# A change to a kernel

A Trainium2 kernel in raw Bass. Each change is traced through the code before it is run; then its result is given, and at the end why.

## The inputs

From the reference program:

~~~python
D_MODEL = 1024
BATCH = 1
SEQ = 256
DEPTH = 1
HEAD_DIM = 64
BLK = 128
A_GROUPS = ((128, 1), (512, 4), (2048, 16))
A_HEADS = 4
B_Q_HEADS = 8
B_KV_HEADS = 2
B_WINDOW = 128
C_HEADS = 4
N_BRANCH = 3
NUM_BUCKETS = 32
MAX_DISTANCE = max(w for w, _ in A_GROUPS)
D_FF = 4 * D_MODEL
CONV_WIDTH = 3
EPS = 1e-6
A_WIDTH = A_HEADS * HEAD_DIM
B_WIDTH = B_Q_HEADS * HEAD_DIM
C_WIDTH = C_HEADS * HEAD_DIM
B_GROUP = B_Q_HEADS // B_KV_HEADS
N_A_GROUP_HEADS = len(A_GROUPS) * A_HEADS
N_BIAS_HEADS = N_A_GROUP_HEADS + B_Q_HEADS
A_QKV_COLS = 3 * N_A_GROUP_HEADS * HEAD_DIM
B_Q_COLS = B_WIDTH
B_KV_COLS = 2 * B_KV_HEADS * HEAD_DIM
C_QKV_COLS = 3 * C_WIDTH
GATE_COLS = N_BRANCH * D_MODEL
OFF_B_Q = A_QKV_COLS
OFF_B_KV = OFF_B_Q + B_Q_COLS
OFF_C = OFF_B_KV + B_KV_COLS
OFF_GATE = OFF_C + C_QKV_COLS
IN_COLS = OFF_GATE + GATE_COLS
SCALE = HEAD_DIM ** -0.5
DEPTH_2 = 2
NA_HEADS = 8
GQA_Q_HEADS = 8
GQA_KV_HEADS = 2
GRID_W = 64
NA_WIN_ROWS = 8
NA_WIN_COLS = 16
def setup_inputs(seed=0):
    out = dict(first_inputs(seed))
    for name, value in second_inputs(seed + 1).items():
        if name != "x":
            out[name + "_2"] = value
    return out
def setup_inputs(seed=0):
    import zlib
    import numpy as np
    out = dict(_drawn_inputs(seed))
    spreads = {}
    factors = {'sinks': 4.972,
     'conv_b': 3.249,
     'norm_mix_2': 8.0,
     'gate_bias_2': 8.0,
     'qk_norm_2': 8.0,
     'na_rpb_2': 6.713,
     'swa_sink_2': 8.0,
     'norm_ffn_2': 8.0}
    for name, (base, spread) in spreads.items():
        noise = np.random.default_rng([zlib.crc32(name.encode()), seed]).standard_normal(out[name].shape)
        drawn = base * np.exp(spread * noise) if base else spread * noise
        out[name] = __import__('jax').numpy.asarray(drawn.astype(out[name].dtype))
    for name, factor in factors.items():
        out[name] = (out[name] * factor).astype(out[name].dtype)
    return out
~~~

## The kernel

This version passes the check below. Parts that the changes do not touch are left out, as marked.

~~~python
from contextlib import ExitStack, contextmanager
from itertools import product as product_of, zip_longest
import numpy as np
import concourse.bass as bass
from concourse import mybir
F32 = mybir.dt.float32
F32R = mybir.dt.float32r
BF16 = mybir.dt.bfloat16
U32 = mybir.dt.uint32
ACT = mybir.ActivationFunctionType
ALU = mybir.AluOpType
AX = mybir.AxisListType
P = 128
D = 1024
S = 256
TT = S // P
KC = D // P
HD = 64
# ... lines 19 to 22 left out
GC = 256
GW = KC * GC
HW = GW // 2
HC = KC // 2
SLOTS = 3
IN_QKV, IN_GATE, BR, WO = 15, 12, 4, 4
# ... lines 29 to 33 left out
G_FF = G_WO + WO
G_LAYER = G_FF + FF_BLOCKS + FF_BLOCKS // 2
L_PROJ, L_GATE, L_PQ = 9, 8, 8
LG_GATE = L_PROJ
LG_BR = LG_GATE + L_GATE
LG_WO = LG_BR + BR
LG_PQ = LG_WO + WO
# ... lines 41 to 44 left out
F_HALF, L_HALF = 2 * G_FF, 2 * G_LAYER
# ... lines 46 to 50 left out
BANDS_PART = (A_H * A_G + B_H) * S // BANDS_PARTS
# ... lines 52 to 62 left out
PH = 8
NKEY = 128
# ... lines 65 to 77 left out
KEYED = PH + 3
C_ID, C_BM, C_NB, C_NA, C_SW, C_COS, C_SIN, C_IOTA, C_END = np.cumsum(
# ... lines 80 to 82 left out
Q_G, Q_BG, Q_SK, Q_QKN, Q_GF, Q_KEYS, Q_END = np.cumsum(
# ... lines 84 to 89 left out
        self.eng, self.sem, self.base, self.n = eng, sem, 0, 0
# ... lines 91 to 105 left out
        before = self.base + self.n
# ... lines 107 to 113 left out
def build(nc, x_in, wstream, consts, bands, par1, par2, rpb, experts, out):
    ctx = ExitStack()
    with ctx:
        def sb(name, shape, dt=F32):
            return ctx.enter_context(nc.sbuf_tensor(name, shape, dt))
        def sem(name):
            return ctx.enter_context(nc.semaphore(name))
        X = sb("x", [P, TT, D])
        HN = sb("h_norm", [P, TT, D])
        FH, FL = sb("feat_hi", [P, KC, S], F32R), sb("feat_lo", [P, KC, S], F32R)
# ... lines 124 to 126 left out
        CONST = sb("consts", [P, C_END])
        PAR = sb("params", [P, max(P_END, Q_END)])
# ... lines 129 to 134 left out
        ps = ctx.enter_context(nc.psum_tensor("ps", [P, 8 * 512], F32))
# ... lines 136 to 144 left out
        ident = CONST[:, C_ID:C_ID + P]
        before = CONST[:, C_BM:C_BM + S]
# ... lines 147 to 151 left out
        LG = (LG0, work[:, w0:w0 + 2056])
# ... lines 153 to 178 left out
        pqT, c0 = carve(arena, 0, 3 * 2, S)
        SC, c0 = carve(arena, c0, KEYED, 2, NKEY)
# ... lines 181 to 202 left out
        def bank(b, n=1):
            return ps[:, b * 512:(b + n) * 512]
# ... lines 205 to 209 left out
        half_done, squares1 = sem("half_done"), sem("squares1")
# ... lines 211 to 215 left out
        lproj_taken = sem("layer_proj_taken")
        merged = sem("merged")
        wo_taken = sem("wo_taken")
# ... lines 219 to 221 left out
        x_ready = sem("x_ready")
# ... lines 223 to 233 left out
        sq_early, var_early = sem("squares_early"), sem("variance_early")
        sc_done, sc_ready = sem("sc_done"), sem("sc_ready")
        topd_ready, texp_ready, routed, gates_ready = sem("topd_ready"), sem("texp_ready"), sem("routed"), sem("gates_ready")
        g_landed = [sem(f"g_landed{i}") for i in range(RING)]
        slot_used = [sem(f"slot_used{i}") for i in range(RING)]
        dots_ready, gelu_ready, w_ready, diag_ready = sem("dots_ready"), sem("gelu_ready"), sem("w_ready"), sem("diag_ready")
# ... lines 240 to 245 stand in the diff
                self.sq = sem(name + "_squares")
                self.var = sem(name + "_var")
                self.std = sem(name + "_std")
                self.rstd = sem(name + "_rstd")
                self.hn = sem(name + "_normed")
                self.xp = sem(name + "_transposed")
                self.hi = sem(name + "_hi")
                self.hT = sem(name + "_hT")
        n_attn, n_post, n_ffn, n_fpost = Norm("n_attn"), Norm("n_post"), Norm("n_ffn"), Norm("n_fpost")
        n_mix, n_peer = Norm("n_mix"), Norm("n_peer")
        def root_table(col):
            nc.scalar.activation(SMALL[:, col:col + 1], ident[:, 0:1], ACT.Sqrt)
# ... lines 258 to 263 left out
        def norm_act(act, nm, src, l, ready=None, between=None, rows=False, first=0, one=None):
            for t in range(TT):
                if t and between:
                    between()
                if ready is not None:
                    act.wait_ge(x_ready, ready + t + 1)
# ... lines 270 to 272 left out
            ins.then_inc(nm.sq, 1)
            act.wait_ge(nm.var, l + 1)
            nc.scalar.activation(std, ssq, ACT.Sqrt).then_inc(nm.std, 1)
            if rows:
                act.wait_ge(nm.rstd, l + 1)
                nc.scalar.activation(HN[:, 1, :], X[:, 1, :], ACT.Copy, scale=rstd[:, 1:2]).then_inc(nm.hn, 1)
        def norm_dve_rstd(dve, nm, l, split=None):
            if split is not None:
                dve.wait_ge(sq_early, split)
                nc.vector.tensor_scalar(ssq_early, ssq_early, 1.0 / D, EPS, ALU.mult, ALU.add).then_inc(var_early, TT)
                dve.wait_ge(var_early, split)
            dve.wait_ge(nm.sq, l + 1)
            if split is not None:
                nc.vector.scalar_tensor_tensor(out=ssq, in0=ssq, scalar=1.0 / D, in1=ssq_early, op0=ALU.mult, op1=ALU.add).then_inc(nm.var, 1)
            else:
                nc.vector.tensor_scalar(ssq, ssq, 1.0 / D, EPS, ALU.mult, ALU.add).then_inc(nm.var, 1)
            dve.wait_ge(nm.std, l + 1)
            nc.vector.reciprocal(rstd, std).then_inc(nm.rstd, 1)
            dve.wait_ge(nm.rstd, l + 1)
        def norm_dve_pre(dve, nm, l, gain_fm, gain_tok, first=None, at=0, split=None):
            norm_dve_rstd(dve, nm, l, split)
            if gain_tok is None:
                nc.vector.tensor_scalar(HN[:, 0, :], X[:, 0, :], rstd[:, 0:1], None, ALU.mult).then_inc(nm.hn, 1)
            else:
                for t in range(TT):
                    nc.vector.scalar_tensor_tensor(out=HN[:, t, :], in0=X[:, t, :], scalar=rstd[:, t:t + 1],
                                                   in1=gain_tok, op0=ALU.mult, op1=ALU.mult).then_inc(nm.hn, 1)
            if first is not None:
                split_lo(dve, first, at)
            for b in range(4):
                dve.wait_ge(nm.hi, 4 * l + b + 1)
# ... lines 304 to 309 left out
                ins.then_inc(nm.hT, 1)
# ... lines 311 to 313 left out
        def norm_act_hi(act, nm, l, gain_fm, first=None, at=0):
            if first is not None:
                split_hi(act, first, at)
            for b in range(4):
                act.wait_ge(nm.xp, 4 * l + b + 1)
# ... lines 319 to 323 left out
                ins.then_inc(nm.hi, 1)
# ... lines 325 to 327 left out
        def keep_warm(pe, turns, b=4):
            with pe.Fori(0, turns):
                for _ in range(4):
                    nc.tensor.matmul(bank(b), ZERO[:, 0:P], ZERO[:, :], start=True, stop=True)
        def norm_pe(pe, nm, l):
            pe.wait_ge(nm.hn, l * TT + TT)
            for b in range(4):
                for c in (2 * b, 2 * b + 1):
                    for t in range(TT):
                        ins = nc.tensor.transpose(ps[:, c * S + t * P:c * S + (t + 1) * P],
                                                  HN[:, t, c * P:(c + 1) * P], ident)
                ins.then_inc(nm.xp, 1)
        def norm_dve_post(dve, ch, nm, gained, split=None):
            norm_dve_rstd(dve, nm, 0, split)
            ch.sync()
# ... lines 343 to 348 stand in the diff
            return X[:, t, :]
        YG = PT.rearrange("p k n -> p (k n)")[:, 0:TT * D].rearrange("p (t d) -> p t d", t=TT)
        def unnormed(t):
            return Y[:, t, :]
        def ff_result(t):
            return ps[:, t * D:(t + 1) * D]
        def held(n):
            q = (n - L_HALF) % L_HALVES - 2 * LG_PQ
            return q - PQ_HELD[0] if n >= L_HALF and q in PQ_HELD else None
        def raw(n):
            return W[:, n % SLOTS, :] if held(n) is None else HELD[:, held(n), :]
        def split_hi(act, n, at=0):
            per = 0 if isinstance(at, int) else at.landed
            base = 0 if isinstance(at, int) else at.halves
            if held(n) is None:
                late = HELD_TURNS if n > L_HALF + 2 * LG_PQ + PQ_HELD[-1] else 0
                act.wait_ge(w_landed[n % SLOTS], per + 16 * (n // SLOTS + 1 - late))
            else:
                act.wait_ge(held_landed[held(n)], at.layer * 16 + 16)
            if n >= SLOTS:
                act.wait_ge(half_done, base + n - SLOTS + 1)
            nc.scalar.activation(WH[:, n % SLOTS, :], raw(n), ACT.Copy).then_inc(w_hi, 1)
        def split_lo(dve, n, at=0):
            base = 0 if isinstance(at, int) else at.halves
            dve.wait_ge(w_hi, base + n + 1)
            nc.vector.tensor_tensor(WL[:, n % SLOTS, :], raw(n), WH[:, n % SLOTS, :], ALU.subtract).then_inc(w_lo, 1)
        def split_pe(pe, n, at=0):
            base = 0 if isinstance(at, int) else at.halves
            pe.wait_ge(w_lo, base + n + 1)
            return WH[:, n % SLOTS, :], WL[:, n % SLOTS, :]
# ... lines 379 to 381 left out
        def product(out, stat, mov, start, stop):
            nc.tensor.matmul(out, stat[0], mov[0], start=start, stop=False)
            nc.tensor.matmul(out, stat[0], mov[1], start=False, stop=False)
            return nc.tensor.matmul(out, stat[1], mov[0], start=False, stop=stop)
        def cols(pair, at, n):
            return tuple(x[:, at:at + n] for x in pair)
        def feat(c, at, n):
            return FH[:, c, at:at + n], FL[:, c, at:at + n]
        def group_fm(pe, g, b, at=0, parts=(range(KC),), also=None, done=0):
            for h in range(2):
# ... lines 392 to 400 left out
                ins.then_inc(half_done, 1)
        def half_fm(pe, n, b, h, at=0):
# ... lines 403 to 405 left out
            ins.then_inc(half_done, 1)
        def half_tok(pe, n, b, h, at=0, also=None):
# ... lines 408 to 416 left out
            ins.then_inc(half_done, 1)
        def group_tok(pe, g, b, at=0, also=None):
# ... lines 419 to 443 left out
        def turns_of(b):
# ... lines 445 to 451 left out
            for side in product_of((0, HD), repeat=4):
                first = [x for x in places if side[x[1] // 512] == x[0]]
                turns = [t for t in (first, [x for x in places if side[x[1] // 512] != x[0]]) if t]
                halves = [[[x for x in t if x[0] == p] for p in (0, HD)] for t in turns]
# ... lines 456 to 476 left out
        def transposed_dve(dve, A, fill, count, dst, l, fills=None):
# ... lines 478 to 494 left out
        def logits_dve(dve, ch, A, b, l=0):
# ... lines 496 to 498 left out
            src, dst, bias = b.ps, b.L[:, :, 0:b.width], b.bias
            if len(bias.shape) == 3 and bias.shape[1] != b.n:
                src = ps[:, 0:b.n * b.width].rearrange("p (n w) -> p n w", n=bias.shape[1])
                dst = LG[b.turn][:, 0:b.n * b.width].rearrange("p (n w) -> p n w", n=bias.shape[1])
# ... lines 503 to 517 left out
        def heads_dve(dve, ch, A, b, l=0):
            n = b.values
            dve.wait_ge(A.pTr, l * A.fills + n + 1)
            dst, src = O[:, b.q, b.col:b.col + b.n * HD], bank(4 + n % 2)[:, 0:b.n * HD]
# ... lines 522 to 555 left out
        def heads_parts(eng, A, fill, l, fills):
            for f in fills:
# ... lines 558 to 562 left out
                else:
                    eng.wait_ge(heads_hi, l * 4 + (0 if A is AT1 else 4) + f + 1)
                    nc.vector.tensor_tensor(two(FL, f), src, two(FH, f), ALU.subtract).then_inc(A.pTt, 1)
# ... lines 566 to 578 left out
        def early_branch_pe(pe, A, b, g0, chunks, l=0, at=0):
# ... lines 580 to 586 left out
        def branches_pe(pe, A, fill, g0, parts, l=0, at=0):
# ... lines 588 to 595 left out
        def merge_act(act, A, fill, g0, l=0, at=0):
# ... lines 597 to 600 left out
            act.wait_ge(half_done, (0 if isinstance(at, int) else at.halves) + last + 1)
            for g in range(BR):
# ... lines 603 to 605 left out
                nc.scalar.activation(two(FH, g), two(MT, g), ACT.Copy).then_inc(mt_hi, 1)
        def merge_dve(dve, ch, A, fill, g0, n_br, gates, l=0, at=0):
# ... lines 608 to 610 left out
            def merge(g):
                base = 0 if isinstance(at, int) else at.halves
                dve.wait_ge(half_done, base + 2 * (g0 + g) + 2)
                b = 3 * (g % 2)
                dst = two(MT, g)
# ... lines 616 to 629 left out
            def lower(g):
                dve.wait_ge(mt_hi, done + g + 1)
                nc.vector.tensor_tensor(two(FL, g), two(MT, g), two(FH, g), ALU.subtract).then_inc(mt_lo, 1)
            for g in range(BR):
                split_lo(dve, 2 * (g0 + g) + SLOTS, at)
                if g < BR - 1:
                    split_lo(dve, 2 * (g0 + g) + 1 + SLOTS, at)
                else:
                    for e in range(BR - 1):
                        lower(e)
                merge(g)
# ... lines 641 to 661 stand in the diff
        PARTS1 = range(0, 2), range(2, 6), range(6, 8)
        PARTS2 = range(0, 4), range(4, 8)
        batches1 = []
        def add1(**kw):
            batches1.append(Batch(len(batches1), sum(b.fills for b in batches1), **kw))
        def half(tile3, c, h, sl):
            return tile3[HD * h:HD * (h + 1), c, sl]
# ... lines 669 to 695 left out
        def turned(b):
# ... lines 697 to 711 left out
        for kind in range(2):
            for q in range(TT):
                rows = []
                for h in range(NQ):
                    if kind == 0:
                        c, k, part = h // 2, 4 + h // 2, h % 2
                        vals = [va[:, t, h * HD:(h + 1) * HD] for t in range(TT)]
                    else:
                        c, k, part = 8 + h % 4, 12, h // 4
# ... lines 721 to 815 left out
        def _(pe):
# ... lines 817 to 860 left out
            def down(n, at, gated, last):
                for j in range(2):
# ... lines 863 to 868 left out
                    ins.then_inc(half_done, 1)
            for j in range(2):
                group_fm(pe, G_FF + j, 6 + j, also=(lambda c: c % 2 or pe.wait_ge(n_ffn.hT, c // 2 + 1)) if j == 0 else None)
# ... lines 872 to 881 left out
            for l in range(LAYERS):
# ... lines 883 to 886 left out
                for what in order2:
                    if what == "G":
                        if g >= 2:
                            pe.wait_ge(lproj_taken, l * N2 + g - 1)
                        (group_tok if g < L_PROJ else group_fm)(pe, G_LAYER + g, 6 + g % 2, at, also=(
                            lambda c: c % 2 or pe.wait_ge(n_mix.hT, l * 4 + c // 2 + 1)) if g == 0 else None)
                        g += 1
                    elif what[0] == "Q":
                        part = what[1]
                        h0, h1 = QK_PARTS[part]
                        pe.wait_ge(qk_ready, l * 3 + 2 * part + 1)
                        transposes_pe(pe, AT2, qk_fill[part], [QK[:, t, c * P:(c + 1) * P] for c in range(h0 // 2, h1 // 2) for t in range(TT)],
                                      l, what[2])
                    elif what[0] == "S":
                        part = what[1].at // TT
                        pe.wait_ge(lpT_taken, l * L_FILLS + qk_fill[part] + QK_FILLS[part])
                        scores_pe(pe, AT2, what[1], l)
                    elif what[0] == "T":
                        pe.wait_ge(lproj_taken, l * N2 + L_PROJ)
# ... lines 906 to 913 left out
                wo_pe(pe, (lproj_taken, l * N2 + L_PROJ + L_GATE), G_LAYER + LG_WO, l, at, turned=n_peer)
                def key_scores(h):
                    pe.wait_ge(lproj_taken, l * N2 + L_PROJ + L_GATE + h + 1)
                    if h >= 2:
                        pe.wait_ge(sc_ready, l * PH + h - 1)
                    for t in range(TT):
                        for s in range(2):
                            ins = nc.tensor.matmul(ps[:, (4 + h % 2) * 512 + (t * 2 + s) * NKEY:(4 + h % 2) * 512 + (t * 2 + s + 1) * NKEY],
# ... lines 922 to 950 stand in the diff
                ins.then_inc(sc_done, 1)
                for j in range(1, PQ_FIRST):
                    pq_free(j)
                    group_fm(pe, G_LAYER + LG_PQ + j, pq_bank(j), at)
                    if j == 1:
                        pe.wait_ge(first_taken, l * 2 + 2)
                        key_scores(1)
                def slot(t, use, r):
                    pe.wait_ge(diag_ready, use * RING + r + 1)
                    for h in range(2):
                        ins = nc.tensor.matmul(bank(2 * t + h), DIAG[:, r, :], ring[:, r, D + h * 512:D + (h + 1) * 512],
# ... lines 962 to 990 left out
        def _(act):
            act.dma_start(X[:, 1, :], x_in[P:S, :]).then_inc(x1_loaded, 16)
            act.dma_start(PAR[:, 0:P_POST], par1[:, 0:P_POST]).then_inc(gains1_loaded, 16)
# ... lines 994 to 996 left out
            nc.scalar.activation(junk[:, 0, :], X[:, 0, :], ACT.Square, accum_out=ssq[:, 0:1]).then_inc(n_attn.sq, 1)
# ... lines 998 to 1001 left out
            nc.scalar.activation(HN[:, 1, :], X[:, 1, :], ACT.Copy, scale=rstd[:, 1:2]).then_inc(n_attn.hn, 1)
            act.wait_ge(gains1_loaded, 16)
            norm_act_hi(act, n_attn, 0, PAR[:, P_G1:P_G1 + KC], first=0)
            def load1(g):
                if 1 <= g < 1 + BANDS_PARTS:
                    part = slice((g - 1) * BANDS_PART, g * BANDS_PART)
                    act.dma_start(bias_all[:, part], bands[:, part]).then_inc(bias_loaded, 16)
                elif g == 9:
                    act.dma_start(CONST[:, C_BM:C_END], consts[:, C_BM:C_END]).then_inc(const_loaded, 16)
                elif g == 10:
                    act.dma_start(PAR[:, P_POST:P_END], par1[:, P_POST:P_END]).then_inc(par1_loaded, 16)
            def take1(g):
                act.wait_ge(half_done, 2 * g + 2)
# ... lines 1015 to 1099 left out
            act.wait_ge(half_done, L_HALF)
            norm_act(act, n_fpost, ff_result, 0, between=lambda: act.wait_ge(ff_gained, 1), one=ff_squared)
            act.wait_ge(na_stored, LAYERS * 2 * NQ * 16)
            for l in range(LAYERS):
                at = At(l, L_HALVES, HELD_TURNS)
                def load():
                    act.dma_start(PAR[:, 0:Q_SK], par2[l, :, 0:Q_SK]).then_inc(gains2_loaded, 16)
                    act.dma_start(PAR[:, Q_SK:Q_END], par2[l, :, Q_SK:Q_END]).then_inc(par2_loaded, 16)
# ... lines 1108 to 1112 left out
                def take2(g):
                    act.wait_ge(half_done, at.halves + L_HALF + 2 * g + 2)
# ... lines 1115 to 1126 left out
                    ins.then_inc(lproj_taken, 1)
                    for part, last in enumerate((3, 6)):
                        h0, h1 = QK_PARTS[part]
                        if g == last:
                            act.wait_ge(lproj_taken, l * N2 + last + 1)
                            nc.scalar.activation(qksq[part], QK[:, :, h0 * HD:h1 * HD], ACT.Square).then_inc(qksq_ready, 1)
                        elif g == last + 1:
                            act.wait_ge(qkvar_ready, l * 2 + part + 1)
                            nc.scalar.activation(hrstd[part], hssq[part], ACT.Sqrt).then_inc(qkstd_ready, 1)
                g, due = 0, []
                for what in order2:
                    if what == "G":
# ... lines 1139 to 1141 left out
                        split_hi(act, L_HALF + 2 * g + 1 + SLOTS, at)
# ... lines 1143 to 1145 left out
                        due += [(what[1], 0), (what[1], 1)]
                    elif what[0] == "O":
                        heads_parts(nc.scalar, AT2, what[1].fill + what[1].copies, l, range(EARLY))
                gates_act(2 * KC, (lproj_taken, l * N2 + L_PROJ + L_GATE))
                merge_act(act, AT2, fill_o2, G_LAYER + LG_BR, l, at)
                wo_halves = at.halves + L_HALF + 2 * LG_WO
                for n in range(2 * WO - 2):
# ... lines 1153 to 1165 stand in the diff
                    nc.scalar.activation(topv, topv, ACT.Exp, scale=rstd[:, t:t + 1], bias=topneg, accum_out=esum).then_inc(texp_ready, 1)
                def take_scores(h):
                    act.wait_ge(sc_done, l * PH + h + 1)
                    for t in range(TT):
                        ins = nc.scalar.activation(SC[:, h if t else PH + h % 3, :, :].rearrange("p s n -> p (s n)"),
                                                   bank(4 + h % 2)[:, t * 2 * NKEY:(t + 1) * 2 * NKEY], ACT.Copy)
                    ins.then_inc(sc_ready, 1)
                def take_query(j):
                    act.wait_ge(half_done, at.halves + L_HALF + 2 * (LG_PQ + j) + 2)
                    nc.scalar.activation(pqT[:, 2 * (j % 3):2 * (j % 3) + 2, :], bank(pq_bank(j)).rearrange("p (t n) -> p t n", t=TT),
                                         ACT.Copy).then_inc(lproj_taken, 1)
# ... lines 1177 to 1197 stand in the diff
                take_query(1)
                take_scores(1)
                hi_query(SLOTS + 3)
                act.wait_ge(n_peer.rstd, l + 1)
                gate_exp(0, 0)
                hi_query(SLOTS + 4)
                take_query(2)
                hi_query(SLOTS + 5)
                def step_act(t, k, b, mixed=None):
                    act.wait_ge(gates_ready, l * ROUTES + k + 1)
                    for c in range(PASSES):
                        for r in range(RING):
# ... lines 1210 to 1216 left out
                            nc.scalar.activation(DIAG[:, r, :], ident, ACT.Copy, scale=gw8[:, r:r + 1]).then_inc(diag_ready, 1)
# ... lines 1218 to 1236 left out
        def _(dve):
            ch = Chain(dve, dve_step)
            dve.wait_ge(x1_loaded, 16)
            nc.vector.tensor_tensor_reduce(junk[:, 1, :], X[:, 1, :], X[:, 1, :], 1.0, 0.0, ALU.mult, ALU.add, ssq[:, 1:2]).then_inc(squares1, 1)
# ... lines 1241 to 1317 left out
            with ch.loop(FF_BLOCKS // 2 - 1, 4) as i:
# ... lines 1319 to 1328 left out
                for j in range(2):
                    dve.wait_ge(half_done, at.halves + F_HALF + 9 + j)
                    ff_parts_dve(i * 2 + 2 + j, j)
            dve.wait_ge(half_done, L_HALF)
            nc.vector.tensor_tensor(Y[:, 1, :], ff_result(1), PAR[:, P_FPOST:P_FPOST + D], ALU.mult).then_inc(ff_gained, 1)
# ... lines 1334 to 1339 left out
            for l in range(LAYERS):
                dve.wait_ge(x_ready, l * 3 + 2 * TT)
# ... lines 1342 to 1347 left out
                def los(g):
                    for n in range(2 * g + SLOTS, min(2 * g + SLOTS + 2, L_HALVES)):
                        split_lo(dve, L_HALF + n, at)
                def heads_var(part):
                    dve.wait_ge(qksq_ready, l * 2 + part + 1)
                    ch.link(nc.vector.tensor_reduce(hssq[part], qksq[part].rearrange("p t (h d) -> p (t h) d", d=HD), AX.X, ALU.add))
                    nc.vector.tensor_scalar(hssq[part], hssq[part], 1.0 / HD, EPS, ALU.mult, ALU.add).then_inc(qkvar_ready, 1)
                def heads_normed(part):
                    h0, h1 = QK_PARTS[part]
                    n = h1 - h0
                    dve.wait_ge(qkstd_ready, l * 2 + part + 1)
# ... lines 1359 to 1364 left out
                for what in order2:
# ... lines 1366 to 1385 left out
                        transposed_dve(dve, AT2, qk_fill[what[1]], h1 - h0, qkT[:, h0 // 2:h1 // 2, :].rearrange("p c n -> p (c n)"), l, what[2])
                    elif what[0] == "T":
                        probs_dve(dve, ch, AT2, what[1], what[2], l)
                    elif what[0] == "O":
                        heads_parts(nc.vector, AT2, what[1].fill + what[1].copies, l, range(EARLY))
                    elif what[0] == "V":
# ... lines 1392 to 1419 stand in the diff
                        at = PH + k % 3 if k < PH else k - PH
                        scores = SC[:, at:at + 1, :, :]
                    else:
                        scores = SC[:, bass.ds(k - PH, 1), :, :]
                    def ranked(j):
                        vals, best, where = scores[:, 0, j, :] if isinstance(k, int) else keys[:, j, :], sv[:, j, :], si[:, j, :]
# ... lines 1426 to 1436 left out
                def paired(rc, k, b, t, gates_free=None):
# ... lines 1438 to 1450 left out
                    def split():
                        rc.sync()
                        nc.vector.tensor_scalar(topneg, topv[:, 0:1], rstd[:, t:t + 1], -1.0, ALU.mult, ALU.mult).then_inc(topd_ready, 1)
# ... lines 1454 to 1463 left out
                    def rows():
# ... lines 1465 to 1470 left out
                        nc.vector.tensor_scalar(EIDX[:, b, :], eF[:, 0, :], lbase, None, ALU.add).then_inc(routed, 1)
                    def gates():
# ... lines 1473 to 1476 left out
                        nc.vector.tensor_scalar(GWT[:, b, :], topv, ersum, None, ALU.mult).then_inc(gates_ready, 1)
                    return sums, first, second, split, matched, taken, rows, gates
                def lo_query(q):
                    if q < 2 * L_PQ:
                        split_lo(dve, L_HALF + 2 * LG_PQ + q, at)
# ... lines 1482 to 1488 left out
                def pick_rows(at, keys_n, shift, out0, free=None):
# ... lines 1490 to 1497 left out
                    for j, eq3 in eqs:
                        rc.step(nc.vector.tensor_tensor(eq3, eq3, view(siF[:, j, :], [0, n], [1, keys_n]), ALU.mult))
                    rc.sync()
                    for j, eq3 in eqs:
                        rc.step(nc.vector.tensor_reduce(eF[:, j, 0:n], eq3, AX.X, ALU.add))
                    rc.sync()
                    if free:
                        dve.wait_ge(*free)
                    return nc.vector.scalar_tensor_tensor(out=EIDX[:, 0, at + out0:at + n], in0=eF[:, 0, out0:n], scalar=float(NKEY),
                                                          in1=eF[:, 1, out0:n], op0=ALU.mult, op1=ALU.add)
                wait_alone(dve, first_taken, l * 2 + 1, dve_passed)
# ... lines 1509 to 1529 stand in the diff
                dve.wait_ge(n_peer.rstd, l + 1)
                rc.sync()
                high0()
                high1()
                rc.link(nc.vector.tensor_tensor(cand.rearrange("p (a b) -> p a b", a=TOPK), view(sv[:, 0, :], [1, TOPK], [0, TOPK]),
                                                view(sv[:, 1, :], [0, TOPK], [1, TOPK]), ALU.add))
                rc.link(nc.vector.match_replace(cand, topv[:, 0:HALF], cand, LOWEST))
                lo_query(5)
                rc.link(nc.vector.max(topv[:, HALF:TOPK], cand))
                rc.link(nc.vector.max_index(sel[:, 0, HALF:TOPK], topv[:, HALF:TOPK], cand))
                nc.vector.tensor_scalar(topneg, topv[:, 0:1], rstd[:, 0:1], -1.0, ALU.mult, ALU.mult).then_inc(topd_ready, 1)
# ... lines 1541 to 1543 left out
                nc.vector.tensor_scalar(GWT[:, 0, :], topv, ersum, None, ALU.mult).then_inc(gates_ready, 1)
                wait_alone(dve, sc_ready, l * PH + 2, dve_passed)
# ... lines 1546 to 1549 left out
                def step_dve(t, k, b, uses, mixed=None):
                    rc = Chain(dve, route_step)
                    pairs = paired(rc, k + 1, 1 - b, min((k + 1) // PH, TT - 1) if isinstance(k, int) else t, l * PICKED + k * TOPK + 1)
                    for c in range(PASSES):
                        use = uses + c
                        if c:
                            if t == 0:
                                wait_alone(dve, sc_ready, l * PH + min(k + 3, PH), dve_passed)
                            halves = keyed(rc, k + 2)
                        for r in range(RING):
                            dve.wait_ge(g_landed[r], use * 16 + 16)
                            nc.vector.tensor_tensor_reduce(ring[:, r, 0:D], HN[:, t, :], ring[:, r, 0:D], 1.0, 0.0,
                                                           ALU.mult, ALU.add, hd[:, r:r + 1]).then_inc(dots_ready, 1)
# ... lines 1563 to 1578 left out
                for t in range(TT):
                    dve.wait_ge(acc_ready, l * TT + t + 1)
                    nc.vector.tensor_tensor(X[:, t, :], X[:, t, :], ps[:, 2 * t * 512:(2 * t + 2) * 512], ALU.add).then_inc(x_ready, 1)
                ch.sync()
                nc.vector.tensor_scalar(lbase, lbase, float(EXPERTS), None, ALU.add).then_inc(dve_step, 1)
# ... lines 1584 to 1670 left out
def kernel(**inputs):
# ... lines 1672 to 1676 left out
    for name, a in laid.items():
        arrays["in_" + name] = np.ascontiguousarray(a, dtype=np.float32)
        args.append(nc.dram_tensor("in_" + name, a.shape, F32, kind="ExternalInput").ap())
# ... lines 1680 to 1682 left out
~~~

## The check

Each version is built for the chip and then run in the instruction-level simulator with its race detector on. The run must end, and the outputs must be finite and agree with the reference within bounds. A version can fail by a data race, a semaphore race, a deadlock, NaN or inf, wrong values, a read of memory that it has not written, or a refusal by the build. The simulator fills memory that was never written with NaN and refuses most reads of bytes that still belong to an earlier tile.

## Change 1, to the kernel above

~~~diff
--- before.py
+++ after.py
@@ -240,6 +240,7 @@
         acc_ready = sem("acc_ready")
         first_query, first_scored, first_taken = sem("first_query"), sem("first_scored"), sem("first_taken")
         first_rows = sem("first_rows")
+        wo_tile, peer_first, add_step = sem("wo_first_tile"), sem("peer_first_tile"), sem("last_sum_first_tile")
         pool_passed, dve_passed = sem("pool_waits_passed"), sem("dve_waits_passed")
         class Norm:
             def __init__(self, name):
@@ -343,6 +344,12 @@
             for t in range(TT):
                 nc.vector.scalar_tensor_tensor(out=X[:, t, :], in0=gained[:, t, :], scalar=rstd[:, t:t + 1], in1=X[:, t, :],
                                                op0=ALU.mult, op1=ALU.add).then_inc(x_ready, 1)
+        def tile_of(x, b, t):
+            return x[:, 2 * b:2 * b + 2, t * P:(t + 1) * P]
+        def turned_tile(b, t):
+            if t == 1:
+                return bank(3 - b)[:, 0:S].rearrange("p (c n) -> p c n", c=2)
+            return bank(b).rearrange("p (c n) -> p c n", c=2)[:, :, t * P:(t + 1) * P]
         def pq_bank(j):
             return 7 - j % 2
         def stream(t):
@@ -641,21 +648,40 @@
             split_lo(dve, 2 * (g0 + BR) - 1 + SLOTS, at)
             lower(BR - 1)
         def turned_pe(pe, nm, l, g):
-            pe.wait_ge(nm.hn, 4 * l + g + 1)
+            pe.wait_ge(nm.hn, 5 * l + g + 1)
             for c in (2 * g, 2 * g + 1):
                 for t in range(TT):
                     ins = nc.tensor.transpose(ps[:, c * S + t * P:c * S + (t + 1) * P], HN[:, t, c * P:(c + 1) * P], ident)
             ins.then_inc(nm.xp, 1)
+        def turned_tile_pe(pe, nm, l, b, t):
+            pe.wait_ge(nm.hn, 5 * l + (b + 1 if b < WO - 1 else WO + t))
+            dst = turned_tile(b, t)
+            for c in range(2):
+                ins = nc.tensor.transpose(dst[:, c, :], HN[:, t, (2 * b + c) * P:(2 * b + c + 1) * P], ident)
+            ins.then_inc(nm.xp, 1)
+        def last_half(pe, n, h, at, l):
+            w = split_pe(pe, n, at)
+            for t in range(TT):
+                for c in range(h * HC, (h + 1) * HC):
+                    ins = product(ps[:, (4 + t) * 512:(4 + t) * 512 + GC], feat(c, t * P, P), cols(w, c % HC * GC, GC), c == 0, c == KC - 1)
+                if h == 1 and t == 0:
+                    ins.then_inc(wo_tile, 1)
+            ins.then_inc(half_done, 1)
         def wo_pe(pe, gates, g0, l=0, at=0, turned=None):
             done = 0 if isinstance(at, int) else l * BR + BR
             for n, (g, h) in enumerate(WO_ORDER):
                 if g < 2:
                     pe.wait_ge(*gates)
+                elif turned and g == WO - 1:
+                    last_half(pe, 2 * g0 + n, h, at, l)
+                    if h == 0:
+                        turned_tile_pe(pe, turned, l, 2, 0)
+                    continue
                 elif h == 0:
                     pe.wait_ge(wo_taken, g - 1 if isinstance(at, int) else l * (WO - 1) + WO + g - 1)
                 half_tok(pe, 2 * g0 + n, 6 + g % 2, h, at,
                          also=(lambda c: c % 2 or pe.wait_ge(mt_lo, done + c // 2 + 1)) if g == 0 else None)
-                if turned and n in (4, 5, 6):
+                if turned and n in (4, 5):
                     turned_pe(pe, turned, l, n - 4)
         def wo_done(g):
             return WO_ORDER.index((g, 1)) + 1
@@ -922,29 +948,43 @@
                                                    pqT[:, 2 * (h % 3) + s, t * P:(t + 1) * P],
                                                    PAR[:, Q_KEYS + s * NKEY:Q_KEYS + (s + 1) * NKEY], start=True, stop=True)
                     ins.then_inc(sc_done, 1)
-                def normed(c):
-                    if c == 4:
-                        turned_pe(pe, n_peer, l, 3)
-                    if c % 2 == 0:
-                        pe.wait_ge(n_peer.hT, l * 4 + c // 2 + 1)
+                def first_part(w, part, t, chunks):
+                    for c in chunks:
+                        ins = product(ps[:, (6 + part) * 512 + t * P:(6 + part) * 512 + (t + 1) * P], cols(w, c * P, P), feat(c, t * P, P),
+                                      c == 0, c == KC - 1)
+                    return ins
                 def pq_free(j):
                     if j >= 2:
                         pe.wait_ge(lproj_taken, l * N2 + L_PROJ + L_GATE + j - 1)
                 def key_score(b, at, t, part):
                     return nc.tensor.matmul(ps[:, b * 512 + at * NKEY:b * 512 + (at + 1) * NKEY], pqT[:, part, t * P:(t + 1) * P],
                                             PAR[:, Q_KEYS + part * NKEY:Q_KEYS + (part + 1) * NKEY], start=True, stop=True)
+                pe.wait_ge(n_peer.hT, l * 6 + 2)
+                parts = [split_pe(pe, L_HALF + 2 * LG_PQ, at)]
+                first_part(parts[0], 0, 0, range(0, 4))
+                turned_tile_pe(pe, n_peer, l, 3, 0)
+                parts.append(split_pe(pe, L_HALF + 2 * LG_PQ + 1, at))
+                first_part(parts[1], 1, 0, range(0, 4))
+                for n, chunks in enumerate((range(4, 6), range(6, 8))):
+                    pe.wait_ge(n_peer.hT, l * 6 + 3 + n)
+                    for part in range(2):
+                        ins = first_part(parts[part], part, 0, chunks)
+                        if n:
+                            ins.then_inc(peer_first, 1)
+                turned_tile_pe(pe, n_peer, l, 2, 1)
+                turned_tile_pe(pe, n_peer, l, 3, 1)
                 for part in range(2):
-                    w = split_pe(pe, L_HALF + 2 * LG_PQ + part, at)
-                    for c in range(KC):
-                        if part == 0:
-                            normed(c)
-                        elif c == HC:
-                            pe.wait_ge(first_query, l + 1)
-                            key_score(4, 0, 0, 0).then_inc(first_scored, 1)
-                        ins = product(ps[:, (6 + part) * 512:(6 + part) * 512 + S], cols(w, c * P, P), feat(c, 0, S), c == 0, c == KC - 1)
+                    pe.wait_ge(first_query, l * 2 + part + 1)
+                    key_score(4 + part, 0, 0, part).then_inc(first_scored, 1)
+                for part in range(2):
+                    if part == 0:
+                        first_part(parts[0], 0, 1, range(0, 4))
+                        pe.wait_ge(n_peer.hT, l * 6 + 6)
+                        ins = first_part(parts[0], 0, 1, range(4, 8))
+                    else:
+                        ins = first_part(parts[1], 1, 1, range(KC))
                     ins.then_inc(half_done, 1)
                 pe.wait_ge(lproj_taken, l * N2 + L_PROJ + L_GATE + 1)
-                key_score(5, 0, 0, 1).then_inc(first_scored, 1)
                 pe.wait_ge(first_taken, l * 2 + 1)
                 for part in range(2):
                     ins = key_score(4, 2 + part, 1, part)
@@ -1153,13 +1193,18 @@
                     split_hi(act, L_HALF + 2 * LG_WO + n + SLOTS, at)
                     if n == 3:
                         root_table(303)
-                for b in range(4):
-                    if b in (0, 2):
-                        act.wait_ge(half_done, wo_halves + 2 * WO - 1 + b // 2)
-                    act.wait_ge(n_peer.xp, 4 * l + b + 1)
+                act.wait_ge(half_done, wo_halves + 2 * WO - 1)
+                for b in range(2):
+                    act.wait_ge(n_peer.xp, 6 * l + b + 1)
                     nc.scalar.activation(two(FH, b), bank(b), ACT.Copy).then_inc(n_peer.hi, 1)
-                    if b == 1:
-                        split_hi(act, L_HALF + 2 * LG_PQ + 1, at)
+                split_hi(act, L_HALF + 2 * LG_PQ + 1, at)
+                def tile_hi(b, t):
+                    nc.scalar.activation(tile_of(FH, b, t), turned_tile(b, t), ACT.Copy).then_inc(n_peer.hi, 1)
+                act.wait_ge(n_peer.xp, 6 * l + 3)
+                act.wait_ge(wo_tile, l + 1)
+                tile_hi(2, 0)
+                act.wait_ge(n_peer.xp, 6 * l + 4)
+                tile_hi(3, 0)
                 split_hi(act, L_HALF + 2 * LG_PQ + 2, at)
                 def gate_exp(k, t):
                     act.wait_ge(topd_ready, l * ROUTES + k + 1)
@@ -1177,21 +1222,27 @@
                 def hi_query(q):
                     if q < 2 * L_PQ:
                         split_hi(act, L_HALF + 2 * LG_PQ + q, at)
-                def take_first(part):
-                    act.wait_ge(half_done, at.halves + L_HALF + 2 * LG_PQ + part + 1)
-                    nc.scalar.activation(pqT[:, part, :], bank(6 + part)[:, 0:S], ACT.Copy).then_inc(lproj_taken if part else first_query, 1)
+                for part in range(2):
+                    act.wait_ge(peer_first, l * 2 + part + 1)
+                    nc.scalar.activation(pqT[:, part, 0:P], bank(6 + part)[:, 0:P], ACT.Copy).then_inc(first_query, 1)
+                for part in range(2):
                     act.wait_ge(first_scored, l * 2 + part + 1)
                     nc.scalar.activation(SC[:, PH, part, :], bank(4 + part)[:, 0:NKEY], ACT.Copy).then_inc(first_taken, 1)
-                take_first(0)
-                hi_query(SLOTS)
-                take_first(1)
-                act.wait_ge(sc_done, l * PH + 1)
-                nc.scalar.activation(SC[:, 0, :, :].rearrange("p s n -> p (s n)"), bank(4)[:, 2 * NKEY:4 * NKEY], ACT.Copy).then_inc(sc_ready, 1)
-                hi_query(SLOTS + 1)
+                for b in (2, 3):
+                    act.wait_ge(n_peer.xp, 6 * l + 3 + b)
+                    tile_hi(b, 1)
                 act.wait_ge(x_ready, l * 3 + 2 * TT + 1)
                 for t in range(TT):
                     ins = nc.scalar.activation(Y[:, t, :], X[:, t, :], ACT.Square, accum_out=ssq[:, t:t + 1])
                 ins.then_inc(n_peer.sq, 1)
+                hi_query(SLOTS)
+                for part in range(2):
+                    act.wait_ge(half_done, at.halves + L_HALF + 2 * LG_PQ + part + 1)
+                    ins = nc.scalar.activation(pqT[:, part, P:S], bank(6 + part)[:, P:S], ACT.Copy)
+                ins.then_inc(lproj_taken, 1)
+                act.wait_ge(sc_done, l * PH + 1)
+                nc.scalar.activation(SC[:, 0, :, :].rearrange("p s n -> p (s n)"), bank(4)[:, 2 * NKEY:4 * NKEY], ACT.Copy).then_inc(sc_ready, 1)
+                hi_query(SLOTS + 1)
                 act.wait_ge(n_peer.var, l + 1)
                 nc.scalar.activation(std, ssq, ACT.Sqrt).then_inc(n_peer.std, 1)
                 hi_query(SLOTS + 2)
@@ -1392,28 +1443,35 @@
                         heads_dve(dve, ch, AT2, what[1], l)
                 merge_dve(dve, ch, AT2, fill_o2, G_LAYER + LG_BR, 2, (gates_on, l + 2), l, at)
                 def lower(b):
-                    dve.wait_ge(n_peer.hi, 4 * l + b + 1)
+                    dve.wait_ge(n_peer.hi, 6 * l + b + 1)
                     nc.vector.tensor_tensor(two(FL, b), bank(b), two(FH, b), ALU.subtract).then_inc(n_peer.hT, 1)
-                for g in range(WO):
-                    if g < WO - 1:
-                        los(LG_WO + g)
-                    else:
-                        lower(0)
-                        lower(1)
+                def tile_lower(b, t):
+                    dve.wait_ge(n_peer.hi, 6 * l + 1 + b + 2 * t)
+                    nc.vector.tensor_tensor(tile_of(FL, b, t), turned_tile(b, t), tile_of(FH, b, t), ALU.subtract).then_inc(n_peer.hT, 1)
+                def tile_sum(t):
+                    at_g = (WO - 1) * GC
+                    dst = X[:, t, at_g:]
+                    added, passed = (add_step, l + 1) if t == 0 else (x_ready, l * 3 + 2 * TT + 1)
+                    nc.vector.tensor_tensor(dst, dst, bank(4 + t)[:, 0:GC], ALU.add).then_inc(added, 1)
+                    dve.wait_ge(added, passed)
+                    nc.vector.tensor_tensor(HN[:, t, at_g:], dst, PAR[:, Q_GF + at_g:Q_GF + D], ALU.mult).then_inc(n_peer.hn, 1)
+                for g in range(WO - 1):
+                    los(LG_WO + g)
                     dve.wait_ge(half_done, at.halves + L_HALF + 2 * LG_WO + wo_done(g))
                     dst = X[:, :, g * GC:(g + 1) * GC]
-                    ins = nc.vector.tensor_tensor(dst, dst, bank(6 + g % 2).rearrange("p (t n) -> p t n", t=TT), ALU.add)
-                    if g < WO - 1:
-                        ins.then_inc(wo_taken, 1)
-                        dve.wait_ge(wo_taken, l * (WO - 1) + WO + g + 1)
-                    else:
-                        ins.then_inc(x_ready, 1)
-                        dve.wait_ge(x_ready, l * 3 + 2 * TT + 1)
+                    nc.vector.tensor_tensor(dst, dst, bank(6 + g % 2).rearrange("p (t n) -> p t n", t=TT), ALU.add).then_inc(wo_taken, 1)
+                    dve.wait_ge(wo_taken, l * (WO - 1) + WO + g + 1)
                     nc.vector.tensor_tensor(HN[:, :, g * GC:(g + 1) * GC], dst,
                                             view(PAR[:, Q_GF + g * GC:Q_GF + (g + 1) * GC], [0, TT], [1, GC]), ALU.mult).then_inc(n_peer.hn, 1)
-                lower(2)
-                lower(3)
+                lower(0)
+                lower(1)
+                dve.wait_ge(wo_tile, l + 1)
+                tile_sum(0)
                 split_lo(dve, L_HALF + 2 * LG_PQ + 1, at)
+                tile_lower(2, 0)
+                dve.wait_ge(half_done, at.halves + L_HALF + 2 * LG_WO + 2 * WO)
+                tile_sum(1)
+                tile_lower(3, 0)
                 split_lo(dve, L_HALF + 2 * LG_PQ + 2, at)
                 def keyed(rc, k):
                     if isinstance(k, int):
@@ -1509,21 +1567,23 @@
                 first_key0()
                 low0, low1 = halves_as_rows(0)
                 low0()
-                lo_query(SLOTS)
                 wait_alone(dve, first_taken, l * 2 + 2, dve_passed)
                 first_key1()
                 low1()
                 nc.vector.scalar_tensor_tensor(out=EIDX[:, 0, 0:1], in0=siF[:, 0, 0:1], scalar=float(NKEY), in1=siF[:, 1, 0:1],
                                                op0=ALU.mult, op1=ALU.add).then_inc(first_rows, 1)
+                tile_lower(2, 1)
+                tile_lower(3, 1)
                 rc.link(nc.vector.tensor_tensor(cand[:, 0:HALF * HALF].rearrange("p (a b) -> p a b", a=HALF), view(sv[:, 0, :], [1, HALF], [0, HALF]),
                                                 view(sv[:, 1, :], [0, HALF], [1, HALF]), ALU.add))
                 rc.link(nc.vector.max(topv[:, 0:HALF], cand[:, 0:HALF * HALF]))
                 rc.link(nc.vector.max_index(sel[:, 0, 0:HALF], topv[:, 0:HALF], cand[:, 0:HALF * HALF]))
                 pick_rows(0, HALF, 3, 1, (n_peer.sq, l + 1)).then_inc(first_rows, 1)
-                lo_query(4)
                 nc.vector.tensor_scalar(ssq, ssq, 1.0 / D, EPS, ALU.mult, ALU.add).then_inc(n_peer.var, 1)
+                lo_query(SLOTS)
                 second_key0()
                 second_key1()
+                lo_query(4)
                 high0, high1 = halves_as_rows(HALF)
                 dve.wait_ge(n_peer.std, l + 1)
                 nc.vector.reciprocal(rstd, std).then_inc(n_peer.rstd, 1)
~~~

### Trace

1. Hunks in order.
- New semaphores `wo_tile`, `peer_first`, `add_step`.
- `tile_of` (2 chunks by 128 tokens of FH/FL) and `turned_tile`: t=0 lies in bank b at stride 256, t=1 in bank 3-b, columns 0:256.
- `turned_pe` counts hn by 5. `turned_tile_pe` is added. `last_half` puts output group g=3 in banks 4 and 5. `wo_pe` drops the `wo_taken` wait for g=3.
- PE first query is split by token tile in banks 6 and 7; first key scores go to banks 4 and 5; `first_query` rises twice a layer.
- Act: six hi steps, early pqT copies, squares moved ahead of the second-tile copies.
- DVE: `tile_sum`, `tile_lower`, with `lo_query` calls moved.

2. hn count, layer l. DVE adds one for each of g=0,1,2, then `tile_sum(0)` and `tile_sum(1)` add one each, 5 in all. `turned_pe` waits 5l+1 and 5l+2. Tiles (2,t) wait 5l+3; (3,0) waits 5l+4 and (3,1) waits 5l+5. Layer 1 starts at 5, as the base says.

3. xp count. PE order is turned 0, turned 1, (2,0), (3,0), (2,1), (3,1): 6. Act waits 6l+1, +2, +3, +4, then `6 * l + 3 + b` = +5, +6. The hi increments come in the same order. DVE waits `6 * l + 1 + b + 2 * t`: (2,0)=3, (3,0)=4, (2,1)=5, (3,1)=6. The hT order is the same, and PE waits 2, 3, 4, 6. All agree.

4. Are banks 4 and 5 free when `last_half` begins? The layer's merges use `b = 3 * (g % 2)`, so an odd g reads banks 3 and up on DVE. The g=0 output halves wait `mt_lo` up to done+4, and `lower(3)` follows `merge(3)`. All merges are therefore read out before g=3. WO_ORDER itself is left out; `wo_done` and the old `n in (4, 5, 6)` with its half_done counts fit positions 4 to 7 being (2,0),(2,1),(3,0),(3,1).

5. Accumulation in `last_half`. At h=0, t=0 starts in bank 4 and t=1 starts in bank 5, one group per bank. The transpose of tile (2,0) between the halves goes to bank 2. At h=1 chunks 4..7 add without start. The Trainium skill's PSUM page says a start clears written-bits of its whole bank; no other start hits banks 4 or 5 meanwhile.

6. Is FH or FL overwritten while still being read? Half (3,0) reads chunks 0..3 for both tiles, and Act waits `2 * WO - 1` = 7 before hi 0 and hi 1. `wo_tile` rises after t=0, chunks 4..7; `tile_hi(2, 0)` and `tile_hi(3, 0)` write only columns 0:128 of those chunks. For t=1 no half_done 8 wait stands directly before `tile_hi(2, 1)`; the one in `split_hi(act, L_HALF + 2 * LG_PQ + 2, at)` comes earlier. The xp 6l+5 that `tile_hi(2, 1)` waits for comes from a PE transpose issued after `last_half` of h=1, and the TensorE page states that matmuls start and complete in program order. FL writes follow the hi waits, so they inherit this.

7. Banks 6 and 7 at the first query. DVE's last reads are g=1 (bank 7) and g=2 (bank 6), each followed by a `wo_taken` wait. PE waits hT 6l+2, which comes after both. The dropped `wo_taken` wait concerned bank 7, which g=3 no longer uses.

8. The second start in bank 6. t=0 finishes all eight chunks before t=1 starts at column 128, so clearing bits harms no open sum. Does Act read bank 6 while PE writes it? Act reads [0:128] after `peer_first`; PE waits `first_query` 2l+1 and 2l+2 before any t=1 product. While Act reads bank 6, PE may finish part 1 in bank 7 or transpose into banks 1 and 0. No overlap.

9. The transposes into banks 1 and 0 replace data that `lower(1)` and `lower(0)` read; hT 6l+2 was waited. While DVE lowers bank 1, Act may read bank 0: different banks. For the t=0 tiles, DVE reads bank 2 only after hi 3, when Act moves to bank 3.

10. Key scores in banks 4 and 5. `tile_sum(0)` reads bank 4 and `tile_sum(1)` reads bank 5; tile (3,1) waited hn 5l+5, after both. Act copies to SC follow `first_scored`. The later `key_score(4, 2 + part, 1, part)` waits `first_taken` 2l+1, after bank 4 was read, and lproj_taken, after the pqT second columns. That lproj_taken sits on the part 1 copy, after the part 0 copy on Act's FIFO, so bank 6 is free for j=1. There is still one increment.

11. DVE dependencies within `tile_sum`: X is written, then `dve.wait_ge(added, passed)`, then read. `add_step` is l+1, and x_ready gets exactly one increment here, 3l+2TT+1. Act's squares wait for it, and tile 0 precedes it through `add_step`.

12. Deadlock, hand run, relative halves (PQ0 = 8). Act splits 8 after half 6, hi 0 and hi 1 after half 7, then splits 9 (needs half 7). DVE: lower 0 and 1, wo_tile, `tile_sum(0)`, lo 9, tile_lower(2,0) on hi 3. PE: hT 2, products of 8, transpose (3,0) on hn 4, lo 9, products of 9. Act does hi 4, then split 10 on half 8. DVE takes half 8, `tile_sum(1)`, lower(3,0), lo 10. PE reaches hT 4 and `peer_first`. No cycle.

13. Continuing: Act copies pqT, PE scores, Act takes both scores and does hi 5 and 6. DVE needs `first_taken` 2l+1 and 2l+2 first, then lowers to hT 6. PE is waiting for hT 6 after its scores are issued, so it proceeds. `pick_rows` waits sq; the squares need only x_ready. Act `hi_query(SLOTS)` waits half PQ0, which needs hT 6, already ahead of `pick_rows`. DVE `lo_query(3)` follows, then `lo_query(4)` needs Act's split after half PQ1. Act's Sqrt needs var, which precedes both. Act's `hi_query(5)` needs PE half PQ2, with lo 10 long done. `take_query(1)` needs lo 11, placed before DVE's std wait. It ends.

14. Shapes: `tile_of` is [P,2,128], `turned_tile` is [P,2,128] in both cases, and a transpose destination is 128 contiguous columns. Each DVE subtraction has one PSUM input and one SBUF input. pqT[:, part, 0:P] and [P:S] together cover what the old copy wrote.

15. Moved squares into Y: its place in memory is left out. Previously it came after sc_ready of head 0; what now follows it is written after it (pqT second tile, SC[0]), and both are written before their reads. Space for three semaphores cannot be totalled from the printed lines, but the additions are small.

16. Weighing: no failure was found. The riskiest new access is `tile_hi(2, 1)` over FH chunks that the last output half reads; it is closed by `act.wait_ge(n_peer.xp, 6 * l + 3 + b)` with PE's in-order completion. The residual risk lies in Y's aliasing and the unseen semaphore total. The forecast is a pass.

Verdict before the run: it passes the check (chance of passing: 83 in 100).

### Result

The version passed the check. It also gave the right result on a Trainium2 chip.

## Why change 1 passed

A near version failed with a data race:

~~~text
PsumBankConflict: PSUM bank conflict (core 0): Activation READ(ps) and the earlier DVE READ(ps) both use PSUM bank 2, partitions 0-31, and nothing orders them: the earlier instruction is DVE instruction #667 and engine Activation is only synchronized with DVE instructions through #665.
Prior Instruction I-13081 : DVE TensorTensor wait:S[n_peer_hi]>=3 out=[dt.float32r@feat_lo_set+1024:[[2048, 128], [256, 2], [1, 128]]] in=[dt.float32@ps_set+1024:[[4096, 128], [256, 2], [1, 128]], dt.float32r@feat_hi_set+1024:[[2048, 128], [256, 2], [1, 128]]] op=AluOpType.subtract  update:S[n_peer_hT]++1
[cut]
~~~

From that version to this one (the hunks that bear on the fault; 5 others are left out):

~~~diff
--- before.py
+++ after.py
@@ -348,6 +348,6 @@
             return x[:, 2 * b:2 * b + 2, t * P:(t + 1) * P]
         def turned_tile(b, t):
-            if (b, t) == (3, 1):
-                return bank(0)[:, 0:S].rearrange("p (c n) -> p c n", c=2)
+            if t == 1:
+                return bank(3 - b)[:, 0:S].rearrange("p (c n) -> p c n", c=2)
             return bank(b).rearrange("p (c n) -> p c n", c=2)[:, :, t * P:(t + 1) * P]
         def pq_bank(j):
@@ -670,5 +676,5 @@
                     last_half(pe, 2 * g0 + n, h, at, l)
                     if h == 0:
-                        turned_pe(pe, turned, l, n - 4)
+                        turned_tile_pe(pe, turned, l, 2, 0)
                     continue
                 elif h == 0:
@@ -972,5 +972,6 @@
                         if n:
                             ins.then_inc(peer_first, 1)
-                turned_last(1)
+                turned_tile_pe(pe, n_peer, l, 2, 1)
+                turned_tile_pe(pe, n_peer, l, 3, 1)
                 for part in range(2):
                     pe.wait_ge(first_query, l * 2 + part + 1)
@@ -1195,16 +1196,14 @@
                 act.wait_ge(half_done, wo_halves + 2 * WO - 1)
                 for b in range(2):
-                    act.wait_ge(n_peer.xp, 5 * l + b + 1)
+                    act.wait_ge(n_peer.xp, 6 * l + b + 1)
                     nc.scalar.activation(two(FH, b), bank(b), ACT.Copy).then_inc(n_peer.hi, 1)
                 split_hi(act, L_HALF + 2 * LG_PQ + 1, at)
                 def tile_hi(b, t):
                     nc.scalar.activation(tile_of(FH, b, t), turned_tile(b, t), ACT.Copy).then_inc(n_peer.hi, 1)
-                act.wait_ge(n_peer.xp, 5 * l + 3)
+                act.wait_ge(n_peer.xp, 6 * l + 3)
                 act.wait_ge(wo_tile, l + 1)
                 tile_hi(2, 0)
-                act.wait_ge(n_peer.xp, 5 * l + 4)
+                act.wait_ge(n_peer.xp, 6 * l + 4)
                 tile_hi(3, 0)
-                act.wait_ge(half_done, wo_halves + 2 * WO)
-                tile_hi(2, 1)
                 split_hi(act, L_HALF + 2 * LG_PQ + 2, at)
                 def gate_exp(k, t):
@@ -1230,6 +1229,7 @@
                     act.wait_ge(first_scored, l * 2 + part + 1)
                     nc.scalar.activation(SC[:, PH, part, :], bank(4 + part)[:, 0:NKEY], ACT.Copy).then_inc(first_taken, 1)
-                act.wait_ge(n_peer.xp, 5 * l + 5)
-                tile_hi(3, 1)
+                for b in (2, 3):
+                    act.wait_ge(n_peer.xp, 6 * l + 3 + b)
+                    tile_hi(b, 1)
                 act.wait_ge(x_ready, l * 3 + 2 * TT + 1)
                 for t in range(TT):
~~~

The easiest place to break is PSUM bank 2. DVE reads it in `tile_lower(2, 0)` while ScalarE moves on to its next copies, and no wait on ScalarE before `peer_first` covers that subtraction. The near version kept tile (2,1) in bank 2: `if (b, t) == (3, 1)` moved only (3,1), and `turned_pe` transposed both token tiles there. ScalarE then ran `tile_hi(2, 1)` after `act.wait_ge(half_done, wo_halves + 2 * WO)`, a PE count that does not include the subtraction.

The message names the DVE side: `ps_set+1024` is bank 2 (2 × 512), and `n_peer_hi>=3` is the wait of tile (2,0) at l=0. The ScalarE side is likely `tile_hi(2, 1)`.

Here `return bank(3 - b)[:, 0:S]` puts (2,1) in bank 1 and (3,1) in bank 0. PE transposes there after `pe.wait_ge(n_peer.hT, l * 6 + 2)`, so `lower(0)` and `lower(1)` have finished, and ScalarE waits for xp 6l+5 and 6l+6. After `tile_hi(2, 0)` ScalarE reads banks 3, 6, 7, 4, 5, 1 and 0 in the printed lines up to the squares.

The deciding rule is in the PSUM skill page and the message: two engines may not touch one bank and quadrant at once, reads included.

The trace in hindsight. Step 9 decided it: the second tiles go to banks 1 and 0 after hT 6l+2, and while DVE reads bank 2 ScalarE "moves to bank 3". Step 16 ranked another access first, the FH write of `tile_hi(2, 1)`, but step 9 had closed the bank risk.

Step 13 is false in "the squares need only x_ready": on ScalarE's in-order queue they also stand behind the waits for xp 6l+5 and 6l+6. The waits resolve, so no cycle follows.

The other counts recompute: hn 5, xp, hi and hT 6 each, `first_query` 2. Step 4 guessed WO_ORDER and the bank extent of the merges, and step 15 rested on Y's unseen place and the semaphore total. The simulator pass and the right result on the chip settle these doubts for this version.

To carry over. When a tiled PSUM hand-off splits one bank between an early and a late tile, check each engine's next read of that bank against the other engine's last one, read against read included. A wait on PE's count orders ScalarE behind DVE's subtraction only if what PE had waited for before it raised the count covers that subtraction.
